# A change to a kernel

A Trainium2 kernel in raw Bass. Each change is traced through the code before it is run; then its result is given, and at the end why.

## The inputs

From the reference program:

~~~python
D_MODEL = 1024
BATCH = 1
SEQ = 1024
DEPTH = 1
DEC_BATCH = 8
DEC_SEQ = 4
PAST_LEN = 2048
PAGE_SIZE = 128
N_HEADS = 8
HEAD_DIM = 64
ATT_WIDTH = N_HEADS * HEAD_DIM
CONV_GROUPS = 8
CONV_GROUP_CH = 64
CONV_CH = CONV_GROUPS * CONV_GROUP_CH
CONV_WIDTH = 3
D_FF = 4 * D_MODEL
Q_BLOCK = 128
EPS = 1e-6
N_MOD = 6
SB_SCALE = 1.0 / math.sqrt(HEAD_DIM)
SB_BIAS_INIT = -8.0
IN_SPLITS = (ATT_WIDTH,) * 3 + (CONV_CH,) * 3 + (D_MODEL,) * 2
IN_WIDTH = sum(IN_SPLITS)
IN_OFFSETS = np.cumsum(IN_SPLITS)[:-1].tolist()
kernel_name = "stickbreak_shortconv_gated_hybrid_step"
_drawn_inputs = setup_inputs
def setup_inputs(seed: int = 0) -> dict:
    key = jax.random.key(seed)
    ks = jax.random.split(key, 24)
    n_pages = PAST_LEN // PAGE_SIZE
    n_used = DEC_BATCH * n_pages
    n_phys = n_used + max(1, n_used // 4)
    f32 = jnp.float32
    nrm = lambda k, s, scale: jax.random.normal(k, s, f32) * scale
    page_table = jax.random.permutation(ks[7], n_phys)[:n_used].reshape(DEC_BATCH, n_pages).astype(jnp.int32)
    return {
        "x_prompt": nrm(ks[0], (BATCH, SEQ, D_MODEL), 1.0),
        "x_sample": nrm(ks[1], (DEC_BATCH, DEC_SEQ, D_MODEL), 1.0),
        "c_prompt": nrm(ks[2], (BATCH, D_MODEL), 1.0),
        "c_sample": nrm(ks[3], (DEC_BATCH, D_MODEL), 1.0),
        "cache_k": nrm(ks[4], (DEPTH, n_phys, PAGE_SIZE, N_HEADS, HEAD_DIM), 1.0),
        "cache_v": nrm(ks[5], (DEPTH, n_phys, PAGE_SIZE, N_HEADS, HEAD_DIM), 1.0),
        "state_conv": nrm(ks[6], (DEPTH, DEC_BATCH, CONV_WIDTH - 1, CONV_CH), 1.0),
        "page_table": page_table,
        "rms_g1": 1.0 + nrm(ks[8], (DEPTH, D_MODEL), 0.02),
        "rms_g2": 1.0 + nrm(ks[9], (DEPTH, D_MODEL), 0.02),
        "w_ada": nrm(ks[10], (DEPTH, D_MODEL, N_MOD * D_MODEL), 0.2 * D_MODEL ** -0.5),
        "b_ada": nrm(ks[11], (DEPTH, N_MOD * D_MODEL), 0.01),
        "w_in": nrm(ks[12], (DEPTH, D_MODEL, IN_WIDTH), D_MODEL ** -0.5),
        "q_norm_g": 1.0 + nrm(ks[13], (DEPTH, HEAD_DIM), 0.02),
        "k_norm_g": 1.0 + nrm(ks[14], (DEPTH, HEAD_DIM), 0.02),
        "sb_bias": SB_BIAS_INIT + nrm(ks[22], (DEPTH, N_HEADS), 0.1),
        "conv_w": nrm(ks[15], (DEPTH, CONV_WIDTH, CONV_CH), CONV_WIDTH ** -0.5),
        "conv_b": nrm(ks[16], (DEPTH, CONV_CH), 0.01),
        "w_att_out": nrm(ks[17], (DEPTH, ATT_WIDTH, D_MODEL), ATT_WIDTH ** -0.5),
        "w_conv_out": nrm(ks[18], (DEPTH, CONV_CH, D_MODEL), CONV_CH ** -0.5),
        "w_o": nrm(ks[19], (DEPTH, D_MODEL, D_MODEL), D_MODEL ** -0.5),
        "w_mlp1": nrm(ks[20], (DEPTH, D_MODEL, D_FF), D_MODEL ** -0.5),
        "w_mlp2": nrm(ks[21], (DEPTH, D_FF, D_MODEL), D_FF ** -0.5),
    }
def setup_inputs(seed=0):
    import zlib
    import numpy as np
    out = dict(_drawn_inputs(seed))
    spreads = {}
    factors = {'cache_k': 8.0,
     'cache_v': 8.0,
     'rms_g2': 8.0,
     'b_ada': 2.856,
     'q_norm_g': 8.0,
     'k_norm_g': 2.93,
     'sb_bias': 8.0,
     'conv_b': 64.0,
     'w_att_out': 8.0,
     'state_conv': 5.905}
    for name, (base, spread) in spreads.items():
        noise = np.random.default_rng([zlib.crc32(name.encode()), seed]).standard_normal(out[name].shape)
        drawn = base * np.exp(spread * noise) if base else spread * noise
        out[name] = __import__('jax').numpy.asarray(drawn.astype(out[name].dtype))
    for name, factor in factors.items():
        out[name] = (out[name] * factor).astype(out[name].dtype)
    return out
~~~

## The kernel

This version passes the check below. Parts that the changes do not touch are left out, as marked.

~~~python
from contextlib import ExitStack
from collections import namedtuple
import numpy as np
import concourse.bass as bass
from concourse import mybir
F32 = mybir.dt.float32
F32R = mybir.dt.float32r
I32 = mybir.dt.int32
ALU = mybir.AluOpType
ACT = mybir.ActivationFunctionType
ds = bass.ds
P = 128
D = 1024
SEQ = 1024
DEC_B = 8
DEC_T = 4
NS = DEC_B * DEC_T
T = SEQ + NS
NCH = 3
CH = T // NCH
LASTP = SEQ - 2 * CH
HD = 64
# ... lines 23 to 25 left out
CONV = 512
CB = CONV // P
FF = 4096
DB = D // P
PAGES = 16
# ... lines 31 to 35 left out
GRP = 4
SCALE = 1.0 / float(np.sqrt(HD))
SMALL = {}
_at = 0
for _n, _w in (("cT", 72), ("b_ada", 48), ("g1", 8), ("g2", 8), ("conv_w", 12), ("conv_b", 4), ("gq", 1), ("gk", 1),
               ("bias8", 8), ("biasrow", 1), ("hist", 64)):
    SMALL[_n] = (_at, _at + _w)
    _at += _w
N_SMALL = _at
# ... lines 45 to 57 stand in the diff
        out += [("m1", f), ("m2", f - 1)]
    return out + [("m2", FFG - 1)]
class Plan:
    def __init__(self):
        self.where = []
# ... lines 63 to 66 left out
        for cb in range(CB):
# ... lines 68 to 70 left out
        self.merge0 = len(self.where)
        self.where += [W_MERGE + b for b in range(DB)]
        self.wo0 = len(self.where)
        self.where += [W_WO + b for b in range(DB)]
        self.mlp0 = len(self.where)
        self.m1_unit, self.m2_unit = {}, {}
        for kind, f in mlp_order():
# ... lines 78 to 86 left out
    def add(self, kind, u, c, eng, banks):
        n = len(self.groups)
        bank = banks[(n - self.base) % len(banks)]
        self.groups.append(Group(kind, u, c, bank, eng, self.counts[eng] + 1, self.held.get(bank)))
        self.counts[eng] += 1
        self.held[bank] = (eng, self.counts[eng])
        for x in u if isinstance(u, tuple) else (u,):
            self.end[x] = n + 1
# ... lines 95 to 97 left out
    def build(self):
# ... lines 99 to 110 left out
        for i in range(16):
            for c in range(NCH):
# ... lines 113 to 129 stand in the diff
                if f == 0:
                    order = [(q, c) for c in range(NCH) for q in (0, 1)] + [(q, c) for q in (2, 3) for c in range(NCH)]
# ... lines 132 to 135 left out
            else:
                for q in range(4):
                    for m in (0, 1):
                        for c in range(NCH):
                            self.add("m2", self.m2_unit[f, q], (f, q, m, c), "d", b5)
# ... lines 141 to 146 stand in the diff
STEPS = []
for _p in range(NPAIR):
    for _i in range(8):
        for _c in range((8 - _i + 3) // 4):
            _n = min(512, SEQ - P * _i - 512 * _c)
            STEPS.append(Step(_p, _i, _c, _n, P * _i + 512 * _c + _n == SEQ))
NSTEP = len(STEPS)
ITEMS = [(g, j) for g in (0, 1) for j in range(-1, PAGES)]
# ... lines 155 to 161 stand in the diff
    for k in range(TICKS):
# ... lines 163 to 171 left out
        if k in ITEM_AT and m > 1:
            TURN_AT[k] = m - 2
        elif m == NITEM and m - 1 not in TURN_AT.values():
# ... lines 175 to 180 stand in the diff
ticks()
SLOTS = ("scores", "dense_a", "sturn", "sscore", "turn", "dense_b", "ada", "av", "sav")
# ... lines 183 to 197 left out
    late = [("dense", u) for u in range(40, len(PLAN.where))]
    return out + [(a, b) for _, a, b in sorted(middle)] + late
RAW = raw_order()
RAW_OF = {x: i for i, x in enumerate(RAW)}
NRAW = 3
ADA_ORDER = [m for kind, m in RAW if kind == "ada"]
ADA_NTH = {m: i for i, m in enumerate(ADA_ORDER)}
# ... lines 205 to 212 left out
KV = kv_order()
KV_OF = {x[:2]: i for i, x in enumerate(KV)}
NKV = 3
def load_order():
    first = RAW_OF["dense", 14]
    late = RAW_OF["dense", 40]
# ... lines 219 to 230 left out
def program(nc, a):
    ctx = ExitStack()
    with ctx:
        here = [1152]
        def put(name, shape, dt, at=None):
            size = int(np.prod(shape[1:])) * 4
            if at is None:
                at = here[0]
                here[0] += (size + 31) // 32 * 32
            assert at + size <= 229344, (name, at + size)
            return nc.alloc_sbuf_tensor_at(name, shape, dt, offset=at)
        small = put("small", [P, N_SMALL], F32)
# ... lines 243 to 249 stand in the diff
        zero = put("zero", [P, 1], F32)
        eps = put("eps", [P, 1], F32)
        raw = [put(f"raw{s}", [P, 1024], F32) for s in range(NRAW)]
        wh = [put(f"wh{s}", [P, 1024], F32R) for s in (0, 1)]
        wl = [put(f"wl{s}", [P, 1024], F32R) for s in (0, 1)]
        act8 = put("act8", [P, DB, T], F32)
# ... lines 256 to 258 left out
        W = here[0]
        top = [W]
        def inw(name, shape, dt, at=None):
            if at is None:
                at = top[0]
                top[0] += (int(np.prod(shape[1:])) * 4 + 31) // 32 * 32
            return put(name, shape, dt, at=at)
# ... lines 266 to 278 left out
        gt = [inw(f"gt{s}", [P, T], F32) for s in (0, 1)]
        up_at = top[0]
        up = inw("up", [P, SEQ + 2], F32)
        us = inw("us", [P, DEC_B, 6], F32)
# ... lines 283 to 290 left out
        qrs = [inw(f"qrs{s}", [P, CH], F32, at=at_at + 1408 * (2 + s)) for s in (0, 1)]
        oyH = inw("oyH", [P, DB, T], F32R, at=W)
# ... lines 293 to 298 stand in the diff
        sc = [inw(f"sc{s}", [P, CH], F32) for s in range(3)]
        sq = [inw(f"sq{s}", [P, CH], F32) for s in (0, 1)]
        rst2 = inw("rst2", [P, T], F32)
        hs2 = inw("hs2", [P, DB, NS], F32)
        smp = [inw(f"smp{s}", [P, NS], F32) for s in (0, 1)]
        mixH = put("mixH", [P, DB, T], F32R, at=hid0)
        mixL = put("mixL", [P, DB, T], F32R, at=hid0 + 4 * DB * T)
# ... lines 306 to 312 stand in the diff
            return small[:, b + lo:e if hi is None else b + hi]
        def tb(name, rows=P, lo=0, hi=None):
            b, e = TABLES[name]
            return tables[0:rows, b + lo:e if hi is None else b + hi]
        ident = tb("ident")
        gate_dram = nc.dram_tensor("gate_scratch", (16, P, T), F32).ap()
# ... lines 319 to 331 stand in the diff
            return slice(c * CH, (c + 1) * CH)
        samp = slice(SEQ, T)
        QK_N = 24
        V0 = PLAN.phase["v"][0]
        MERGE0, WO0, MLP0 = (PLAN.phase[n][0] for n in ("merge", "wo", "mlp"))
# ... lines 337 to 339 left out
        def _(sp):
# ... lines 341 to 385 left out
            def load_gates(b):
                if b < 4:
                    sp.wait_ge(S["split_lo"], 2 * NCH)
                else:
                    sp.wait_ge(S["mix_lo"], NCH * (b - 3))
# ... lines 391 to 397 stand in the diff
            for b in range(4):
# ... lines 399 to 418 left out
        def _(pool):
            steps = [0]
            def mark(inst):
                inst.then_inc(S["pool_step"], 1)
                steps[0] += 1
# ... lines 424 to 429 stand in the diff
                i = RAW_OF["dense", u]
                free = PLAN.free_at(u)
                if free:
                    pool.wait_ge(S["dense_done"], free)
                pool.wait_ge(S[f"raw_in{i % NRAW}"], 16 * (i // NRAW + 1))
                src = raw[i % NRAW]
                mark(pool.tensor_tensor(wh[u % 2][:, :], src[:, :], zero[:, 0:1].to_broadcast([P, 1024]), ALU.add))
                pool.wait_ge(S["pool_step"], steps[0])
                pool.tensor_tensor(wl[u % 2][:, :], src[:, :], wh[u % 2][:, :].bitcast(F32), ALU.subtract)\
                    .then_inc(S["split"], 1)
# ... lines 440 to 448 left out
                pool.tensor_tensor(wvL[:, :, n], src, wvH[:, :, n].bitcast(F32), ALU.subtract).then_inc(S["split"], 1)
# ... lines 450 to 468 left out
            ends = {PLAN.free_at(u): u for u in range(14, 42)}
            for k in range(TICKS):
# ... lines 471 to 474 left out
                if k in ITEM_AT:
# ... lines 476 to 482 stand in the diff
            pe.wait_ge(S["small_in"], 48)
            pe.wait_ge(S["consts"], 1)
# ... lines 485 to 488 left out
            def three(out, triples, halfway=None):
                n, end = 0, 3 * len(triples) - 1
                for xh, xl, yh, yl in triples:
                    for x, y in ((xh, yh), (xl, yh), (xh, yl)):
                        mm = pe.matmul(out, x, y, start=n == 0, stop=n == end)
# ... lines 494 to 500 left out
            def dense(g, src_h, src_l, kts=range(DB), halfway=None):
                u, c = GROUPS[g].u, GROUPS[g].c
                pe.wait_ge(S["split"], u + 1)
                release(g)
                three(bank[GROUPS[g].bank][:, 0:CH],
                      [(*wcols(u, kt), src_h[:, kt, chunk(c)], src_l[:, kt, chunk(c)]) for kt in kts], halfway)\
                    .then_inc(S["dense_done"], 1)
            def ada(m, out):
# ... lines 509 to 516 stand in the diff
                    mm = pe.matmul(bank[c][:, 0:CH], ones[:, :], sqx[b % 2][:, chunk(c)], start=b == 0, stop=b == DB - 1)
                mm.then_inc(S["rms_done"], 1)
            pe.wait_ge(S["c_ready"], 1)
            def first_units(kt):
                pe.wait_ge(S["h_lo"], kt + 1)
                pe.wait_ge(S["h_sample"], kt + 1)
                for g in range(6):
                    u, c = GROUPS[g].u, GROUPS[g].c
                    out = bank[GROUPS[g].bank][:, 0:CH]
                    x, xl = wcols(u, kt)
                    pe.matmul(out, x, hH[:, kt, chunk(c)], start=kt == 0, stop=False)
                    pe.matmul(out, xl, hH[:, kt, chunk(c)], start=False, stop=False)
                    mm = pe.matmul(out, x, hL[:, kt, chunk(c)], start=False, stop=kt == DB - 1)
                    if kt == DB - 1:
                        mm.then_inc(S["dense_done"], 1)
            pe.wait_ge(S["split"], 2)
            for kt in range(DB):
# ... lines 534 to 544 stand in the diff
                if g >= 2:
                    pe.wait_ge(S["qk_rs"], g - 1)
                if g < 2:
                    pe.wait_ge(S["mods_done"], 16)
# ... lines 549 to 566 left out
            def scores(k):
                st = STEPS[k]
                for h in (0, 1):
                    half = slice(HD * h, HD * h + HD)
                    if k:
                        pe.wait_ge(S["beta_done"], 2 * (k - 1) + h + 1)
# ... lines 573 to 579 stand in the diff
            def turn(k):
                st = STEPS[k]
                for h in (0, 1):
# ... lines 583 to 588 left out
                    for j in range(st.n // P):
                        mm = pe.transpose(bank[4 + h][:, j * P:(j + 1) * P], beta[x % 4][:, 1 + j * P:1 + (j + 1) * P], ident)
                    mm.then_inc(S["at_done"], 1)
            def values(k):
# ... lines 593 to 605 stand in the diff
                    pe.wait_ge(S["qb_ready"], 1)
                pe.wait_ge(S["beta_done"], min(2 * k + 1, 2 * NSTEP))
# ... lines 608 to 641 left out
            def gather(g):
# ... lines 643 to 645 left out
                for p in range(NPAIR):
                    mm = pe.matmul(g_ps[:, 16 * p:16 * p + 16], osel[:, p * P:(p + 1) * P], tb("selG"), start=True, stop=True)
                mm.then_inc(S["s_g"], 1)
            for k in range(TICKS):
                if k < NSTEP:
# ... lines 651 to 656 stand in the diff
                    sample_scores(ITEM_AT[k], k)
# ... lines 658 to 672 left out
            for g in range(MERGE0, WO0):
                c = GROUPS[g].c
                if g < MERGE0 + 2 * NCH:
                    pe.wait_ge(S["split_lo"], 2 * c + (1 if GROUPS[g].kind == "ya" else 2))
                dense(g, oyH, oyL, kts=range(4) if GROUPS[g].kind == "ya" else range(4, 8))
            def rms2(n):
                b, c = GROUPS[WO0 + n].u - PLAN.wo0, GROUPS[WO0 + n].c
# ... lines 680 to 700 stand in the diff
                        pe.wait_ge(S["hid_lo"], 12 * (f + 1))
                    u = GROUPS[g].u
                    pe.wait_ge(S["split"], u + 1)
# ... lines 704 to 708 left out
        def _(act):
            steps = [0]
            def mark(inst):
                inst.then_inc(S["act_step"], 1)
                steps[0] += 1
            def own():
# ... lines 715 to 723 stand in the diff
                    act.wait_ge(S["rms_done"], b - 1)
                act.activation(sqx[b % 2][:, :], xt[:, b, :], ACT.Square).then_inc(S["squares"], 1)
            act.wait_ge(S["rms_done"], DB)
# ... lines 727 to 770 left out
            def probability(k):
                st = STEPS[k]
                for h in (0, 1):
# ... lines 774 to 777 left out
                    act.activation(beta[x % 4][:, 1:st.n + 1], bank[2 + h][:, 0:st.n], ACT.Sigmoid,
                                   bias=sm("bias8", 2 * st.p + h, 2 * st.p + h + 1), scale=SCALE).then_inc(S["beta_done"], 1)
            def sample_probability(m):
                n = NS if ITEMS[m][1] < 0 else PAGE
                act.wait_ge(S["s_z"], m + 1)
                if m >= 2:
# ... lines 784 to 790 stand in the diff
                if kind == "hc":
                    act.wait_ge(S["dense_done"], g + 1)
                    act.activation(gt[0][:, chunk(c)], ps, ACT.Copy).then_inc(S["bank_act"], 1)
                elif kind == "gate":
                    n = u - 24
                    if c == 0 and n >= 2:
                        act.wait_ge(S[f"spill{n % 2}"], 16 * (n // 2 + (CB if n % 2 else 0)))
                    if c == 0 and n == 1:
                        act.wait_ge(S["spill1"], 16 * CB)
                    act.wait_ge(S["dense_done"], g + 1)
# ... lines 801 to 806 stand in the diff
                if what == "gate":
                    act.wait_ge(S["bank_act"], GROUPS[g].at)
                    act.dma_start(gate_dram[n], gt[n % 2][:, :]).then_inc(S[f"spill{n % 2}"], 16)
# ... lines 810 to 812 left out
            def split_hi(c):
                act.wait_ge(S["o_out"], 8 * NPAIR)
                act.wait_ge(S["s_o"], 2)
                act.activation(oyH[:, 0:NPAIR, chunk(c)], act8[:, 0:NPAIR, chunk(c)], ACT.Copy).then_inc(S["split_hi"], 1)
                act.wait_ge(S["yc_in"], 16 * CB)
                act.activation(oyH[:, NPAIR:DB, chunk(c)], act8[:, NPAIR:DB, chunk(c)], ACT.Copy).then_inc(S["split_hi"], 1)
            for k in range(TICKS):
                if k < NSTEP:
# ... lines 821 to 842 stand in the diff
                b, c = GROUPS[WO0 + n].u - PLAN.wo0, GROUPS[WO0 + n].c
                act.wait_ge(S["x1_done"], n + 1)
                if n >= 2:
# ... lines 846 to 872 stand in the diff
                    f, q, c = GROUPS[g].c
                    act.wait_ge(S["dense_done"], g + 1)
# ... lines 875 to 881 left out
        def _(dve):
            steps = [0]
            ts, tt, stt, cp = dve.tensor_scalar, dve.tensor_tensor, dve.scalar_tensor_tensor, dve.tensor_copy
            def mark(inst):
                inst.then_inc(S["dve_step"], 1)
                steps[0] += 1
            def own():
                dve.wait_ge(S["dve_step"], steps[0])
            def f(t):
                return t.bitcast(F32)
            def per_sequence(col):
                return mods[:, col, 1:9].unsqueeze(2).to_broadcast([P, DEC_B, DEC_T])
            def by_sequence(t):
# ... lines 895 to 906 stand in the diff
                    ts(mods[:, m, :], ps, x, gain, ALU.add, ALU.mult).then_inc(S["mods_done"], 1)
# ... lines 908 to 913 stand in the diff
                dve.wait_ge(S["mods_done"], 2 * b + 2)
                x, t = xt[:, b, 0:SEQ], hs[b % 2]
                stt(x, x, mods[:, DB + b, 0:1], rst[:, 0:SEQ], ALU.mult, ALU.mult).then_inc(S["scaled"], 1)
# ... lines 917 to 1023 left out
                    .then_inc(S["s_o"], 1)
            def convolve(cb):
# ... lines 1026 to 1048 stand in the diff
                cb = (u - 12) // 3
                if kind == "C":
                    dve.wait_ge(S["dense_done"], g + 1)
                    dve.wait_ge(S["bank_act"], GROUPS[g - NCH].at)
                    if c < NCH - 1:
                        tt(up[:, chunk(c)], ps, gt[0][:, chunk(c)], ALU.mult).then_inc(S["bank_dve"], 1)
                        return
                    mark(cp(us[:, :, 4:6], sm("hist", 16 * cb, 16 * cb + 16).rearrange("p (b j) -> p b j", j=2)))
# ... lines 1057 to 1065 stand in the diff
                    if c == NCH - 1:
                        dve.wait_ge(S["bank_dve"], GROUPS[g].at)
                        dve.sem_inc(S["yc_ready"], 1)
            def split_lo(c):
                for n, blocks in enumerate((slice(0, NPAIR), slice(NPAIR, DB))):
                    dve.wait_ge(S["split_hi"], 2 * c + n + 1)
                    tt(oyL[:, blocks, chunk(c)], act8[:, blocks, chunk(c)], f(oyH[:, blocks, chunk(c)]), ALU.subtract)\
                        .then_inc(S["split_lo"], 1)
# ... lines 1074 to 1091 stand in the diff
                    sample_out(TURN_AT[k] // (PAGES + 1))
                    sample_gathered(TURN_AT[k] // (PAGES + 1))
# ... lines 1094 to 1100 stand in the diff
                    g = MERGE0 + 2 * n + part
                    x = act8[:, 2 * (b % 4) + part, chunk(c)]
                    dve.wait_ge(S["dense_done"], g + 1)
                    tt(x, bank[GROUPS[g].bank][:, 0:CH], x, ALU.mult).then_inc(S["bank_dve"], 1)
                dve.wait_ge(S["bank_dve"], GROUPS[MERGE0 + 2 * n + 1].at)
# ... lines 1106 to 1112 stand in the diff
            for n in range(NCH * DB):
                merged(n)
# ... lines 1115 to 1117 left out
            def gated_add(g, col, b, c, before, done=None):
                ps = bank[GROUPS[g].bank]
# ... lines 1120 to 1136 left out
            def add_wo(n):
                g = WO0 + n
                b, c = GROUPS[g].u - PLAN.wo0, GROUPS[g].c
                dve.wait_ge(S[f"x_in{b}"], 32)
                gated_add(g, 16 + b, b, c, evictions("wo", "d"), S["x1_done"] if c == 2 else None)
# ... lines 1142 to 1154 stand in the diff
                    def sample_mods(m0):
                        return mods[:, m0:m0 + DB, 1:9].unsqueeze(3).to_broadcast([P, DB, DEC_B, DEC_T])
                    by_b = hs2[:, :, :].rearrange("p k (b t) -> p k b t", b=DEC_B)
                    mark(tt(hs2[:, :, :], act8[:, :, samp], rst2[:, samp].unsqueeze(1).to_broadcast([P, DB, NS]), ALU.mult))
                    own()
# ... lines 1160 to 1182 stand in the diff
                    fg, q, c = GROUPS[g].c
                    dve.wait_ge(S["bank_act"], GROUPS[g].at)
# ... lines 1185 to 1207 left out
def lay(x):
# ... lines 1209 to 1227 left out
    def table(name):
        b, e = TABLES[name]
        return tables[:, b:e]
# ... lines 1231 to 1235 left out
    for g in (0, 1):
        valid = (new[None, :] // 4 == GRP * g + r[:, None] // 32) & (new[None, :] % 4 > r[:, None] % 4)
# ... lines 1238 to 1243 stand in the diff
    weights = np.concatenate([columns(x["w_ada"][0]), columns(x["w_in"][0]), merge, columns(x["w_o"][0]),
# ... lines 1245 to 1258 left out
    tail = res["out_tail"].transpose(1, 0, 2).reshape(CONV, 18).T
# ... lines 1260 to 1278 left out
~~~

## The check

Each version is built for the chip and then run in the instruction-level simulator with its race detector on. The run must end, and the outputs must be finite and agree with the reference within bounds. A version can fail by a data race, a semaphore race, a deadlock, NaN or inf, wrong values, a read of memory that it has not written, or a refusal by the build. The simulator fills memory that was never written with NaN and refuses most reads of bytes that still belong to an earlier tile. The race detector takes semaphore waits and drains, with what follows from them, as order. Queue order serves between TensorE's matmuls and transposes, except in the row-tile case below; on another engine it does not order a compute instruction's write after an earlier compute instruction's read, whatever the distance. It also counts as data races, when nothing orders them, two engines on one PSUM bank and 32-partition quadrant, reads included; two matmuls from different row tiles of one tiling mode into one bank and quadrant; and two Pool instructions in which different Q7 cores both read or both write the same 16 partitions, the cores being counted from each operand's start partition. A wait on an engine's compute instruction covers its earlier compute instructions. Most reads of SBUF or PSUM bytes last written under another tensor's name are refused, padding included.

## Change 1, to the kernel above

~~~diff
--- before.py
+++ after.py
@@ -45,13 +45,19 @@
 TABLES = {}
 _at = 0
 for _n, _w in (("ident", 128), ("headones", 128), ("scanmask", 513), ("trikeys", 128), ("newkeep", 66), ("newvalid", 256),
-               ("selG", 16), ("headrow", 8)):
+               ("selG", 16), ("headrow", 8), ("sel9", 9)):
     TABLES[_n] = (_at, _at + _w)
     _at += _w
 N_TABLES = _at
 W_ADA, W_IN, W_MERGE, W_WO, W_M1, W_M2 = 0, 48, 88, 96, 104, 136
 N_UNITS = 168
 Group = namedtuple("Group", "kind u c bank eng at before")
+def by_chunks(blocks):
+    return [(b, c) for c in range(NCH) for b in blocks]
+def by_blocks(blocks):
+    return [(b, c) for b in blocks for c in range(NCH)]
+MERGE_ORDER = by_blocks(range(6)) + by_chunks((6, 7))
+WO_ORDER = by_chunks((0, 1)) + by_blocks(range(2, 6)) + by_chunks((6, 7))
 def mlp_order():
     out = [("m1", 0)]
     for f in range(1, FFG):
@@ -113,17 +119,12 @@
                 self.add("gate", 24 + i, c, "a", (0, 1))
         b5 = (0, 1, 2, 3, 4)
         self.start("merge")
-        for b in range(DB):
-            for c in range(NCH):
-                self.add("ya", self.merge0 + b, c, "d", b5)
-                self.add("yb", self.merge0 + b, c, "d", b5)
+        for b, c in MERGE_ORDER:
+            self.add("ya", self.merge0 + b, c, "d", b5)
+            self.add("yb", self.merge0 + b, c, "d", b5)
         self.start("wo")
-        for b in range(6):
-            for c in range(NCH):
-                self.add("wo", self.wo0 + b, c, "d", b5)
-        for c in range(NCH):
-            for b in (6, 7):
-                self.add("wo", self.wo0 + b, c, "d", b5)
+        for b, c in WO_ORDER:
+            self.add("wo", self.wo0 + b, c, "d", b5)
         self.start("mlp")
         for kind, f in mlp_order():
             if kind == "m1":
@@ -141,6 +142,11 @@
     def free_at(self, u):
         before = u - 6 if u in (12, 13) else u - 2
         return self.end[before] if before >= 0 else 0
+SC_NTH = {}
+for _c in range(NCH):
+    for _b in range(DB if _c == 1 else 5):
+        SC_NTH[_c, _b] = len(SC_NTH)
+SC_SLOT = {_x: _n % 3 for _x, _n in SC_NTH.items()}
 PLAN = Plan()
 GROUPS = PLAN.groups
 Step = namedtuple("Step", "p i c n final")
@@ -155,7 +161,7 @@
 NITEM = len(ITEMS)
 TICKS = 51
 MIX0 = PLAN.phase["mix"][0]
-DENSE_A, DENSE_B, ITEM_AT, TURN_AT, ADA_AT = {}, {}, {}, {}, {}
+DENSE_A, DENSE_B, ITEM_AT, TURN_AT, ADA_AT, ADA_TURN_AT = {}, {}, {}, {}, {}, {}
 def ticks():
     g, m, n = MIX0, 0, 16
     end = PLAN.phase["merge"][0]
@@ -175,6 +181,7 @@
             TURN_AT[k] = m - 1
         if k % 3 != 0 and n < 48:
             ADA_AT[k] = n
+            ADA_TURN_AT[k + 1] = n
             n += 1
     assert g == end and m == NITEM and n == 48, (g, end, m, n)
     assert sorted(TURN_AT.values()) == list(range(NITEM)), TURN_AT
@@ -243,7 +250,8 @@
         tables = put("tables", [P, N_TABLES], F32)
         ones = put("ones", [P, P], F32)
         mods = put("mods", [P, NMOD * DB, 9], F32)
-        cT = put("cT", [P, DB, 9], F32)
+        cT = put("cT", [P, DB, 32], F32)
+        ada_y = [put(f"ada_y{s}", [P, P], F32) for s in (0, 1)]
         b1 = put("b1", [P, 16], F32)
         tail = put("tail", [P, CB, 18], F32)
         pages = put("pages", [1, DEC_B * PAGES], I32)
@@ -293,6 +301,7 @@
         oyL = inw("oyL", [P, DB, T], F32R, at=W + 4 * DB * T)
         h2H = inw("h2H", [P, DB, T], F32R, at=W)
         h2L = inw("h2L", [P, DB, T], F32R, at=W + 4 * DB * T)
+        h2f = inw("h2f", [P, DB, T], F32, at=W + 4 * DB * T)
         top[0] = W + 8 * DB * T
         rel = [inw(f"rel{s}", [P, CH], F32) for s in (0, 1)]
         rsq = [inw(f"rsq{s}", [P, CH], F32) for s in (0, 1)]
@@ -306,7 +315,7 @@
         hidH = [put(f"hidH{s}", [P, 4, T], F32R, at=hid0 + 32 * T * s) for s in (0, 1)]
         hidL = [put(f"hidL{s}", [P, 4, T], F32R, at=hid0 + 32 * T * s + 16 * T) for s in (0, 1)]
         bank = [ctx.enter_context(nc.psum_tensor(f"bank{b}", [P, 512], F32)) for b in range(8)]
-        sz_ps, ada_ps, st_ps, o_ps = bank[2][:, 0:P], bank[3][:, 0:9], bank[4][:, 0:P], bank[6][:, 0:P]
+        sz_ps, ada_ps, st_ps, o_ps = bank[2][:, 0:P], bank[3][:, 0:P], bank[4][:, 0:P], bank[6][:, 0:P]
         O_ps, g_ps = bank[7], bank[7][:, 0:64]
         def sm(name, lo=0, hi=None):
             b, e = SMALL[name]
@@ -319,13 +328,13 @@
         yc_dram = nc.dram_tensor("yc_scratch", (CB, P, T), F32).ap()
         S = {n: ctx.enter_context(nc.semaphore(n)) for n in """
             small_in x_in0 x_in1 x_in2 x_in3 x_in4 x_in5 x_in6 x_in7 consts raw_in0 raw_in1 raw_in2 split pool_step wv_done
-            csig c_ready squares rms_done rstd dense_done bank_dve bank_act dve_step act_step
+            csig c_ready ada_copied ada_turned conv_first squares rms_done rstd dense_done bank_dve bank_act dve_step act_step
             ada_done mods_done scaled h_hi h_lo h_sample qk_sq qk_sum qk_rs qk_ready kout vout
             z_done beta_done scan_done a_done at_done at_out av_done o_out
             qb_ready s_z s_beta s_scan s_a s_t s_at s_av s_osel s_g s_o
             kv_in0 kv_in1 kv_in2 spill0 spill1 conv_ready yc_ready tail_ready tail_out
             yc_in split_hi split_lo gate_in0 gate_in1 gate_in2 gate_in3 t1_done mix_add mix_hi mix_lo
-            x1_done squares2 rms2_done rstd2 scaled2 h2_hi h2_lo hid_hi hid_lo y_ready y_out
+            x1_done squares2 rms2_done rstd2 scaled2 h2_hi h2_lo p_scaled p_hi p_lo hid_hi hid_lo y_ready y_out
         """.split()}
         block = ctx.enter_context(nc.Block())
         def chunk(c):
@@ -391,7 +400,7 @@
                 for part in (0, 1):
                     sp.dma_start(act8[:, 2 * (b % 4) + part, :], gate_dram[2 * b + part]).then_inc(S[f"gate_in{b % 4}"], 16)
             def load_x(b):
-                sp.wait_ge(S["mix_lo"], NCH * (5 + b // 2))
+                sp.wait_ge(S["mix_lo"], (15, 18, 24, 24)[b // 2])
                 sp.dma_start(act8[:, b, :], a["xT"][:, b, :]).then_inc(S[f"x_in{b}"], 16)
             sp.wait_ge(S["spill0"], 16 * 8)
             sp.wait_ge(S["spill1"], 16 * (CB + 8))
@@ -424,6 +433,7 @@
             mark(pool.memset(zero[:, :], 0.0))
             mark(pool.memset(eps[:, :], EPS))
             mark(pool.memset(ones[:, :], 1.0))
+            mark(pool.memset(cT[:, :, :], 0.0))
             pool.wait_ge(S["pool_step"], steps[0])
             pool.sem_inc(S["consts"], 1)
             def split(u):
@@ -476,7 +486,24 @@
                     sample_a(ITEM_AT[k])
                 if k in DENSE_B and DENSE_B[k] + 1 in ends:
                     split(ends[DENSE_B[k] + 1])
-            for u in range(42, len(PLAN.where)):
+            def second_scaled(c):
+                cols = slice(c * CH, c * CH + (CH if c < 2 else LASTP))
+                pool.wait_ge(S["rstd2"], c + 1)
+                pool.wait_ge(S["x1_done"], 20 + 2 * c)
+                for b in (5, 6, 7):
+                    pool.tensor_tensor(h2f[:, b, cols], act8[:, b, cols], rst2[:, cols], ALU.mult)\
+                        .then_inc(S["p_scaled"], 1)
+                for b in (5, 6, 7):
+                    pool.wait_ge(S["p_hi"], (3 if c else 0) + b - 4)
+                    pool.tensor_tensor(h2L[:, b, cols], h2f[:, b, cols], h2H[:, b, cols].bitcast(F32), ALU.subtract)\
+                        .then_inc(S["p_lo"], 1)
+            for u in range(42, PLAN.mlp0):
+                split(u)
+            second_scaled(0)
+            split(PLAN.mlp0)
+            split(PLAN.mlp0 + 1)
+            second_scaled(2)
+            for u in range(PLAN.mlp0 + 2, len(PLAN.where)):
                 split(u)
         @block.tensor
         def _(pe):
@@ -509,8 +536,14 @@
                 i = RAW_OF["ada", m]
                 pe.wait_ge(S[f"raw_in{i % NRAW}"], 16 * (i // NRAW + 1))
                 for kt in range(DB):
-                    mm = pe.matmul(out, raw[i % NRAW][:, kt * P:(kt + 1) * P], cT[:, kt, :], start=kt == 0, stop=kt == DB - 1)
+                    at = 32 * (kt % 4)
+                    mm = pe.matmul(out[at:at + 32, :], cT[:, kt, :], raw[i % NRAW][:, kt * P:(kt + 1) * P],
+                                   start=kt < 4, stop=kt >= 4, tile_position=(0, at))
                 mm.then_inc(S["ada_done"], 1)
+            def ada_turn(m, out):
+                n = ADA_NTH[m]
+                pe.wait_ge(S["ada_copied"], n + 1)
+                pe.matmul(out[:, 0:9], ada_y[n % 2][:, :], tb("sel9"), start=True, stop=True).then_inc(S["ada_turned"], 1)
             for b in range(DB):
                 pe.wait_ge(S["squares"], b + 1)
                 for c in range(NCH):
@@ -534,11 +567,13 @@
                 for m in (kt, DB + kt):
                     if kt:
                         pe.wait_ge(S["mods_done"], ADA_NTH[m] - 1)
-                    ada(m, bank[6 + m // DB][:, 0:9])
+                    ada(m, bank[6 + m // DB][:, 0:P])
                 if kt == 0:
                     pe.wait_ge(S["rstd"], NCH)
-                    continue
-                first_units(kt - 1)
+                else:
+                    first_units(kt - 1)
+                for m in (kt, DB + kt):
+                    ada_turn(m, bank[6 + m // DB])
             first_units(DB - 1)
             def head_sums(g):
                 pe.wait_ge(S["qk_sq"], g + 1)
@@ -573,7 +608,9 @@
                     if h == 0 and k - 1 in ITEM_AT:
                         pe.wait_ge(S["s_beta"], ITEM_AT[k - 1] + 1)
                     if h == 1 and k - 1 in ADA_AT:
-                        pe.wait_ge(S["mods_done"], ADA_NTH[ADA_AT[k - 1]] + 1)
+                        pe.wait_ge(S["ada_copied"], ADA_NTH[ADA_AT[k - 1]] + 1)
+                    if h == 1 and k - 1 in ADA_TURN_AT:
+                        pe.wait_ge(S["mods_done"], ADA_NTH[ADA_TURN_AT[k - 1]] + 1)
                     at = P * st.i + 512 * st.c
                     pe.matmul(bank[2 + h][:, 0:st.n], act8[half, st.p, P * st.i:P * st.i + P],
                               act8[half, NPAIR + st.p, at:at + st.n], start=True, stop=True).then_inc(S["z_done"], 1)
@@ -593,13 +630,14 @@
                 st = STEPS[k]
                 if st.c == 0 and k:
                     pe.wait_ge(S["o_out"], 8 * st.p + st.i)
-                for h in (0, 1):
-                    pe.wait_ge(S["at_out"], 2 * k + h + 1)
-                    head = slice((2 * st.p + h) * HD, (2 * st.p + h + 1) * HD)
-                    for j in range(st.n // P):
+                pe.wait_ge(S["at_out"], 2 * k + 2)
+                for j in range(st.n // P):
+                    for h in (0, 1):
+                        head = slice((2 * st.p + h) * HD, (2 * st.p + h + 1) * HD)
                         mm = pe.matmul(o_ps[HD * h:HD * h + HD, :], vsb[:, st.i + 4 * st.c + j, head], AT[h][:, j * P:(j + 1) * P],
                                        start=st.c == 0 and j == 0, stop=st.final and j == st.n // P - 1)
-                    mm.then_inc(S["av_done"], 1)
+                        if j == st.n // P - 1:
+                            mm.then_inc(S["av_done"], 1)
             def sample_scores(m, k):
                 g, j = ITEMS[m]
                 if m == 0:
@@ -651,6 +689,9 @@
                     scores(k)
                 if k in DENSE_A:
                     dense(DENSE_A[k], hH, hL)
+                if k in ADA_TURN_AT:
+                    pe.wait_ge(S["beta_done"], min(2 * k + 2, 2 * NSTEP))
+                    ada_turn(ADA_TURN_AT[k], ada_ps)
                 if k in TURN_AT:
                     sample_turn(TURN_AT[k], k)
                 if k in ITEM_AT:
@@ -680,21 +721,29 @@
                 pe.wait_ge(S["squares2"], n + 1)
                 pe.matmul(bank[5 + c][:, 0:CH], ones[:, :], sq[n % 2][:, :], start=b == 0, stop=b == DB - 1)\
                     .then_inc(S["rms2_done"], 1)
-            pe.wait_ge(S["mix_lo"], NCH * DB)
+            def sums_during(n):
+                for x in {21: (), 22: (), 23: (20, 21)}.get(n, (n - 1,) if n else ()):
+                    rms2(x)
             pe.wait_ge(S["s_o"], 2)
             for n in range(QK_N):
-                dense(WO0 + n, mixH, mixL, halfway=(lambda n=n: rms2(n - 1)) if n else None)
+                if n < 6:
+                    pe.wait_ge(S["mix_lo"], 20 + 2 * WO_ORDER[n][1])
+                dense(WO0 + n, mixH, mixL, halfway=lambda n=n: sums_during(n))
+            def last_sums():
+                rms2(22)
+                rms2(23)
             for g in range(MLP0, len(GROUPS)):
                 if GROUPS[g].kind == "m1":
                     f, q, c = GROUPS[g].c
                     if f == 0:
-                        pe.wait_ge(S["h2_lo"], DB * (c + 1) + (c == NCH - 1))
+                        pe.wait_ge(S["h2_lo"], (5, 13, 19)[c])
+                        pe.wait_ge(S["p_lo"], (3, 3, 6)[c])
                     u = GROUPS[g].u
                     pe.wait_ge(S["split"], u + 1)
                     release(g)
                     three(bank[GROUPS[g].bank][:, 0:CH],
                           [(*wcols(u, kt), h2H[:, kt, chunk(c)], h2L[:, kt, chunk(c)]) for kt in range(DB)],
-                          (lambda: rms2(QK_N - 1)) if g == MLP0 else None).then_inc(S["dense_done"], 1)
+                          last_sums if g == MLP0 else None).then_inc(S["dense_done"], 1)
                 else:
                     f, q, m, c = GROUPS[g].c
                     if q == m == c == 0:
@@ -715,9 +764,9 @@
                 act.wait_ge(S["act_step"], steps[0])
             act.preload_act_table_set("sigmoid_and_others")
             act.wait_ge(S["small_in"], 48)
-            act.activation(cT[:, :, :].rearrange("p k c -> p (k c)"), sm("cT"), ACT.Sigmoid).then_inc(S["csig"], 1)
+            act.wait_ge(S["consts"], 1)
+            act.activation(cT[:, :, 0:9], sm("cT").rearrange("p (k c) -> p k c", k=DB), ACT.Sigmoid).then_inc(S["csig"], 1)
             act.preload_act_table_set("natural_log_exp_and_others")
-            act.wait_ge(S["consts"], 1)
             for b in range(DB):
                 act.wait_ge(S[f"x_in{b}"], 16)
                 if b >= 2:
@@ -784,7 +833,15 @@
                     act.wait_ge(S["s_t"], m - 1)
                 act.activation(sbeta[m % 2][:, 1:n + 1], sz_ps[:, 0:n], ACT.Sigmoid, bias=sm("biasrow"), scale=SCALE)\
                     .then_inc(S["s_beta"], 1)
-            spills = {}
+            spills, firsts = {}, {}
+            def convolve_first(cb, g):
+                w, bias = sm("conv_w", cb, cb + 1), sm("conv_b", cb, cb + 1)
+                if cb:
+                    act.wait_ge(S["spill1"], 16 * cb)
+                act.wait_ge(S["bank_dve"], GROUPS[g].at)
+                act.activation(gt[1][:, 0:SEQ], up[:, 2:SEQ + 2], ACT.Identity, scale=w, bias=bias).then_inc(S["conv_first"], 1)
+                act.activation(gt[1][:, samp].rearrange("p (b t) -> p b t", b=DEC_B), us[:, :, 2:6], ACT.Identity, scale=w, bias=bias)\
+                    .then_inc(S["conv_first"], 1)
             def evict(g, k):
                 kind, u, c = GROUPS[g].kind, GROUPS[g].u, GROUPS[g].c
                 ps = bank[GROUPS[g].bank][:, 0:CH]
@@ -801,6 +858,8 @@
                     act.activation(gt[n % 2][:, chunk(c)], ps, ACT.Sigmoid).then_inc(S["bank_act"], 1)
                     if c == NCH - 1:
                         spills[k + 1] = ("gate", n, g)
+                elif kind == "C" and c == NCH - 1:
+                    firsts[k if DENSE_A.get(k) == g else k + 1] = ((u - 12) // 3, g)
                 elif kind == "B" and c == NCH - 1:
                     spills[k + 1] = ("yc", (u - 12) // 3, g)
             def spill(what, n, g):
@@ -821,22 +880,24 @@
                     probability(k)
                 if k in spills:
                     spill(*spills[k])
+                if k in firsts:
+                    convolve_first(*firsts.pop(k))
+                if k > NSTEP:
+                    split_hi(k - NSTEP - 1)
                 if k in DENSE_A:
                     evict(DENSE_A[k], k)
                 if k in ITEM_AT:
                     sample_probability(ITEM_AT[k])
                 if k in DENSE_B:
                     evict(DENSE_B[k], k)
-                if k == NSTEP + 1:
-                    split_hi(0)
+                if k in firsts:
+                    convolve_first(*firsts.pop(k))
             spill(*spills[TICKS])
             act.wait_ge(S["tail_ready"], 1)
             act.dma_start(a["tail"], tail[:, :, :]).then_inc(S["tail_out"], 16)
-            split_hi(1)
             split_hi(2)
             act.preload_act_table_set("natural_log_exp_and_others")
-            for n in range(NCH * DB):
-                b, c = n // NCH, n % NCH
+            for n, (b, c) in enumerate(MERGE_ORDER):
                 act.wait_ge(S["mix_add"], n + 1)
                 act.activation(mixH[:, b, chunk(c)], act8[:, 2 * (b % 4), chunk(c)], ACT.Copy).then_inc(S["mix_hi"], 1)
             def square2(n):
@@ -846,27 +907,45 @@
                     act.wait_ge(S["rms2_done"], n - 1)
                 act.activation(sq[n % 2][:, :], act8[:, b, chunk(c)], ACT.Square).then_inc(S["squares2"], 1)
             def inverse2(c):
-                act.wait_ge(S["rms2_done"], 18 + 2 * c + 2)
+                act.wait_ge(S["rms2_done"], 20 + 2 * c)
                 mark(act.activation(rst2[:, chunk(c)], bank[5 + c][:, 0:CH], ACT.Ln, scale=1.0 / D, bias=eps[:, :]))
                 own()
                 act.activation(rst2[:, chunk(c)], rst2[:, chunk(c)], ACT.Exp, scale=-0.5).then_inc(S["rstd2"], 1)
-            def second_hi(c):
-                n = CH if c < 2 else LASTP
-                if c == 2:
-                    act.wait_ge(S["scaled2"], 17)
-                    act.activation(h2H[:, :, samp], hs2[:, :, :], ACT.Copy).then_inc(S["h2_hi"], 1)
-                for b in range(DB):
-                    x = DB * c + b
-                    act.wait_ge(S["scaled2"], x + 1 + (c == 2))
-                    act.activation(h2H[:, b, c * CH:c * CH + n], sc[x % 3][:, 0:n], ACT.Identity, bias=mods[:, 24 + b, 0:1])\
-                        .then_inc(S["h2_hi"], 1)
-            for n in range(18):
+            seen = [0]
+            def second_hi(c, blocks):
+                for b in blocks:
+                    seen[0] += 1
+                    act.wait_ge(S["scaled2"], seen[0])
+                    if b is None:
+                        act.activation(h2H[:, :, samp], hs2[:, :, :], ACT.Copy).then_inc(S["h2_hi"], 1)
+                        continue
+                    n = CH if c < 2 else LASTP
+                    act.activation(h2H[:, b, c * CH:c * CH + n], sc[SC_SLOT[c, b]][:, 0:n], ACT.Identity,
+                                   bias=mods[:, 24 + b, 0:1]).then_inc(S["h2_hi"], 1)
+            def second_pool(c):
+                cols = slice(c * CH, c * CH + (CH if c < 2 else LASTP))
+                for b in (5, 6, 7):
+                    x = h2f[:, b, cols]
+                    act.wait_ge(S["p_scaled"], (3 if c else 0) + b - 4)
+                    mark(act.activation(x, x, ACT.Identity, scale=mods[:, 32 + b, 0:1], bias=mods[:, 24 + b, 0:1]))
+                    own()
+                    act.activation(h2H[:, b, cols], x, ACT.Copy).then_inc(S["p_hi"], 1)
+            for n in range(20):
                 square2(n)
-            for c in range(NCH):
-                square2(18 + 2 * c)
-                square2(19 + 2 * c)
-                inverse2(c)
-                second_hi(c)
+            inverse2(0)
+            second_hi(0, range(2))
+            second_pool(0)
+            second_hi(0, range(2, 5))
+            for n in (20, 21, 22):
+                square2(n)
+            inverse2(1)
+            square2(23)
+            second_hi(1, range(5))
+            inverse2(2)
+            second_hi(1, range(5, DB))
+            second_hi(2, (None, 0, 1))
+            second_pool(2)
+            second_hi(2, range(2, 5))
             x = 0
             for g in range(MLP0, len(GROUPS)):
                 if GROUPS[g].kind == "m1":
@@ -895,12 +974,18 @@
                 return t.rearrange("p (b t) -> p b t", b=DEC_B)
             dve.wait_ge(S["small_in"], 48)
             dve.wait_ge(S["csig"], 1)
-            tt(cT[:, :, :], sm("cT").rearrange("p (k c) -> p k c", k=DB), cT[:, :, :], ALU.mult).then_inc(S["c_ready"], 1)
+            tt(cT[:, :, 0:9], sm("cT").rearrange("p (k c) -> p k c", k=DB), cT[:, :, 0:9], ALU.mult).then_inc(S["c_ready"], 1)
             mark(ts(b1[:, 0:8], sm("b_ada", 8, 16), 1.0, None, ALU.add))
             mark(ts(b1[:, 8:16], sm("b_ada", 32, 40), 1.0, None, ALU.add))
             own()
+            def ada_copy(m, ps):
+                n = ADA_NTH[m]
+                dve.wait_ge(S["ada_done"], n + 1)
+                if n >= 2:
+                    dve.wait_ge(S["ada_turned"], n - 1)
+                cp(ada_y[n % 2][:, :], ps).then_inc(S["ada_copied"], 1)
             def modulation(m, ps):
-                dve.wait_ge(S["ada_done"], ADA_NTH[m] + 1)
+                dve.wait_ge(S["ada_turned"], ADA_NTH[m] + 1)
                 if 8 <= m < 16 or 32 <= m < 40:
                     x = b1[:, m - 8:m - 7] if m < 16 else b1[:, m - 24:m - 23]
                     gain = sm("g1", m - 8, m - 7) if m < 16 else sm("g2", m - 32, m - 31)
@@ -908,6 +993,8 @@
                 else:
                     ts(mods[:, m, :], ps, sm("b_ada", m, m + 1), None, ALU.add).then_inc(S["mods_done"], 1)
             for b in range(DB):
+                for m in (b, DB + b):
+                    ada_copy(m, bank[6 + m // DB][:, 0:P])
                 for m in (b, DB + b):
                     modulation(m, bank[6 + m // DB][:, 0:9])
                 dve.wait_ge(S["rstd"], NCH)
@@ -1026,23 +1113,18 @@
                 def w(j):
                     return sm("conv_w", j * CB + cb, j * CB + cb + 1)
                 y, ys = gt[1][:, 0:SEQ], by_sequence(gt[1][:, samp])
-                if cb:
-                    dve.wait_ge(S["spill1"], 16 * cb)
-                own()
-                mark(cp(tail[:, cb, 0:2], up[:, 0:2]))
-                last = cp(tail[:, cb, 2:18].rearrange("p (b j) -> p b j", j=2), us[:, :, 0:2])
-                if cb == CB - 1:
-                    last.then_inc(S["tail_ready"], 1)
-                else:
-                    mark(last)
-                mark(ts(y, up[:, 2:SEQ + 2], w(0), sm("conv_b", cb, cb + 1), ALU.mult, ALU.add))
-                mark(ts(ys, us[:, :, 2:6], w(0), sm("conv_b", cb, cb + 1), ALU.mult, ALU.add))
-                own()
+                dve.wait_ge(S["conv_first"], 2 * cb + 2)
                 mark(stt(y, up[:, 1:SEQ + 1], w(1), y, ALU.mult, ALU.add))
                 mark(stt(ys, us[:, :, 1:5], w(1), ys, ALU.mult, ALU.add))
+                mark(cp(tail[:, cb, 0:2], up[:, 0:2]))
                 own()
                 mark(stt(y, up[:, 0:SEQ], w(2), y, ALU.mult, ALU.add))
                 mark(stt(ys, us[:, :, 0:4], w(2), ys, ALU.mult, ALU.add))
+                ends = cp(tail[:, cb, 2:18].rearrange("p (b j) -> p b j", j=2), us[:, :, 0:2])
+                if cb == CB - 1:
+                    ends.then_inc(S["tail_ready"], 1)
+                else:
+                    mark(ends)
             def evict(g):
                 kind, u, c = GROUPS[g].kind, GROUPS[g].u, GROUPS[g].c
                 ps = bank[GROUPS[g].bank][:, 0:CH]
@@ -1057,9 +1139,10 @@
                     mark(tt(up[:, c * CH:SEQ], ps[:, 0:LASTP], gt[0][:, c * CH:SEQ], ALU.mult))
                     tt(us[:, :, 0:4], by_sequence(ps[:, LASTP:CH]), by_sequence(gt[0][:, samp]), ALU.mult)\
                         .then_inc(S["bank_dve"], 1)
-                    dve.wait_ge(S["bank_dve"], GROUPS[g].at)
-                    convolve(cb)
                 elif kind == "B":
+                    if c == 0:
+                        dve.wait_ge(S["bank_dve"], GROUPS[g - 1].at)
+                        convolve(cb)
                     dve.wait_ge(S["dense_done"], g + 1)
                     own()
                     tt(gt[1][:, chunk(c)], ps, gt[1][:, chunk(c)], ALU.mult).then_inc(S["bank_dve"], 1)
@@ -1074,18 +1157,23 @@
             for k in range(TICKS):
                 if k < NSTEP:
                     keep_and_scan(k)
-                if k in DENSE_A:
+                late = k in DENSE_A and GROUPS[DENSE_A[k]].kind == "B" and GROUPS[DENSE_A[k]].c == 0
+                if k in DENSE_A and not late:
                     evict(DENSE_A[k])
+                if k in ADA_TURN_AT:
+                    modulation(ADA_TURN_AT[k], ada_ps[:, 0:9])
                 if k in TURN_AT:
                     sample_turned(TURN_AT[k])
                 if k in ITEM_AT:
                     sample_scan(ITEM_AT[k])
                 if 0 < k <= NSTEP:
                     turned(k - 1)
+                if late:
+                    evict(DENSE_A[k])
                 if k in DENSE_B:
                     evict(DENSE_B[k])
                 if k in ADA_AT:
-                    modulation(ADA_AT[k], ada_ps)
+                    ada_copy(ADA_AT[k], ada_ps)
                 if 0 < k <= NSTEP and STEPS[k - 1].final:
                     out_block(k - 1)
                 if k in TURN_AT and TURN_AT[k] in (PAGES, NITEM - 1):
@@ -1094,7 +1182,7 @@
             for c in range(NCH):
                 split_lo(c)
             def merged(n):
-                b, c = n // NCH, n % NCH
+                b, c = MERGE_ORDER[n]
                 if c == 0:
                     dve.wait_ge(S[f"gate_in{b % 4}"], 32 * (b // 4 + 1))
                 for part in (0, 1):
@@ -1106,7 +1194,7 @@
                 x = act8[:, 2 * (b % 4), chunk(c)]
                 tt(x, x, act8[:, 2 * (b % 4) + 1, chunk(c)], ALU.add).then_inc(S["mix_add"], 1)
             def merged_lo(n):
-                b, c = n // NCH, n % NCH
+                b, c = MERGE_ORDER[n]
                 dve.wait_ge(S["mix_hi"], n + 1)
                 tt(mixL[:, b, chunk(c)], act8[:, 2 * (b % 4), chunk(c)], f(mixH[:, b, chunk(c)]), ALU.subtract)\
                     .then_inc(S["mix_lo"], 1)
@@ -1142,13 +1230,16 @@
                 if c < 2:
                     dve.wait_ge(S["bank_dve"], GROUPS[g].at)
                     dve.sem_inc(S["x1_done"], 1)
-            def second_lo(k, c, n):
-                b = k % DB
-                dve.wait_ge(S["h2_hi"], k + 1 + (c == 2))
-                stt(h2L[:, b, c * CH:c * CH + n], sc[k % 3][:, 0:n], mods[:, 24 + b, 0:1], f(h2H[:, b, c * CH:c * CH + n]),
+            done = [0]
+            def second_lo(c, b, n):
+                cols = slice(c * CH, c * CH + n)
+                done[0] += 1
+                dve.wait_ge(S["h2_hi"], done[0])
+                stt(h2L[:, b, cols], sc[SC_SLOT[c, b]][:, 0:n], mods[:, 24 + b, 0:1], f(h2H[:, b, cols]),
                     ALU.add, ALU.subtract).then_inc(S["h2_lo"], 1)
             def second_norm(c):
                 n = CH if c < 2 else LASTP
+                cols = slice(c * CH, c * CH + n)
                 dve.wait_ge(S["rstd2"], c + 1)
                 dve.wait_ge(S["x1_done"], 20 + 2 * c)
                 if c == 2:
@@ -1160,23 +1251,25 @@
                     mark(tt(by_b, by_b, sample_mods(32), ALU.mult))
                     own()
                     tt(by_b, by_b, sample_mods(24), ALU.add).then_inc(S["scaled2"], 1)
-                    dve.wait_ge(S["h2_hi"], 17)
+                    done[0] += 1
+                    dve.wait_ge(S["h2_hi"], done[0])
                     tt(h2L[:, :, samp], hs2[:, :, :], f(h2H[:, :, samp]), ALU.subtract).then_inc(S["h2_lo"], 1)
-                for b in range(DB):
-                    k = DB * c + b
-                    if k >= 3:
-                        dve.wait_ge(S["h2_lo"], k - 2 + (c == 2))
-                    stt(sc[k % 3][:, 0:n], act8[:, b, c * CH:c * CH + n], mods[:, 32 + b, 0:1], rst2[:, c * CH:c * CH + n],
+                blocks = range(DB) if c == 1 else range(5)
+                for b in blocks:
+                    if SC_NTH[c, b] >= 3:
+                        dve.wait_ge(S["h2_lo"], SC_NTH[c, b] - 2 + (c == 2))
+                    stt(sc[SC_SLOT[c, b]][:, 0:n], act8[:, b, cols], mods[:, 32 + b, 0:1], rst2[:, cols],
                         ALU.mult, ALU.mult).then_inc(S["scaled2"], 1)
                     if b:
-                        second_lo(k - 1, c, n)
-                second_lo(DB * c + DB - 1, c, n)
-            for n in range(18):
+                        second_lo(c, b - 1, n)
+                second_lo(c, blocks[-1], n)
+            for n in range(20):
                 add_wo(n)
-            for c in range(NCH):
-                add_wo(18 + 2 * c)
-                add_wo(19 + 2 * c)
-                second_norm(c)
+            second_norm(0)
+            for n in range(20, 24):
+                add_wo(n)
+            second_norm(1)
+            second_norm(2)
             x = 0
             for g in range(MLP0, len(GROUPS)):
                 if GROUPS[g].kind == "m1":
@@ -1238,6 +1331,7 @@
         table("newkeep")[:, 33 * g + 1:33 * g + 33] = ~valid
         table("newvalid")[0:NS, P * g:P * g + P] = valid.T
     table("selG")[:] = (r[:, None] // 32 == np.arange(16)[None, :] // 4) & (r[:, None] % 4 == np.arange(16)[None, :] % 4)
+    table("sel9")[:] = r[:, None] % 32 == np.arange(9)[None, :]
     table("headrow")[:] = (r[:, None] // 4) % NH == np.arange(NH)[None, :]
     w2 = x["w_mlp2"][0].reshape(FFG, 4, P, 4, 256).transpose(0, 3, 2, 1, 4).reshape(4 * FFG, P, 1024)
     merge = np.concatenate([columns(x["w_att_out"][0]), columns(x["w_conv_out"][0])], 2)
~~~

### Trace

1. Hunks in order.
 - Tables gain `sel9` (9 columns). `MERGE_ORDER` and `WO_ORDER` re-order groups. `SC_SLOT` numbers the `sc` buffers. `ADA_TURN_AT[k+1]=n` is new.
 - SBUF: `cT` becomes [P,8,32]; `ada_y` is two [P,128] tiles; `h2f` aliases `h2L`. `ada_ps` widens to bank 3, 0:128.
 - Semaphores: `ada_copied`, `ada_turned`, `conv_first`, `p_scaled`, `p_hi`, `p_lo`.
 - SP: `load_x` thresholds. Pool: memset of `cT`, and `second_scaled`.
 - PE: `ada` with tile positions, `ada_turn`, `scores` waits, head-interleaved `values`, `sums_during`, new MLP waits.
 - ACT: `convolve_first`, earlier `split_hi`, `second_pool`. DVE: `ada_copy`, `late` evict, shorter `convolve`, `second_norm` over fewer blocks.

2. `ada` arithmetic. Stationary `cT[:, kt, :]` is [128,32], moving raw is [128,128], output `out[at:at+32,:]` with at = 0,32,64,96. kt 0..3 start one quadrant each; kt 4..7 accumulate there. The Trainium skill's PSUM page says `first_mm` clears bank × written quadrants, so four starts in one bank do not disturb each other. All share row tile 0. `ada_turn` takes `ada_y.T @ sel9`, with `r%32 == j`, summing the four quadrants into [128,9]. Values agree, and columns 9..31 of `cT` are zero from the memset, ordered to ACT by `consts`.

3. `ada_y` reuse. Copy n waits `ada_turned >= n-1`, so turn n-2 has read that slot. `ada_turn` waits `ada_copied >= n+1`. In the prologue, `mods_done >= ADA_NTH[m]-1` precedes the rewrite of banks 6 and 7. These counts close.

4. Bank 3 inside the ticks. `ADA_AT` holds k = 1,2,4,5,...,46,47; `ADA_TURN_AT` holds 2,3,5,6,...,47,48. At tick 2, `scores(2)` h=1 waits for `ada_copied` of tick 1's unit, then writes bank 3. `ada_turn(16)` waits `beta_done >= 6`, then writes bank 3, 0:9. DVE `modulation(16)` reads those columns after `ada_turned`. The same tick also holds `ADA_AT[2]=17`, whose eight matmuls write bank 3, 0:128. What makes them wait for modulation 16's read?

5. The new `mods_done` wait stands in `scores(k)` for `k - 1 in ADA_TURN_AT`, so it runs at tick 3, after `ada(17)`. `ada` itself waits only `raw_in`. The previous scheme was safe here because `scores(k)` waited for `mods_done` of the preceding tick, so nothing further was needed before `ada` for the modulation read. Now `scores(2)` covers only the copy. The call site of `ada` is among the left-out lines and unaltered.

6. Indirect order, at ticks k ≡ 2 mod 3. DVE runs `keep_and_scan(k)`, evict, `modulation`, then `sample_turned` and `turned(k-1)`. A PE wait on either of the last two would cover the read. `values(k-1)` waits `at_out`, yet `SLOTS` lists "ada" before "av", and DVE copies in that order also. `turn(k-1)` shares bank 4 with `st_ps`, so a tick with `TURN_AT` plausibly waits for `sample_turned`; a tick without one has no visible DVE wait after `modulation`. The second dense group's release concerns bank 0 or 1, and the earlier work on it.

7. Does every k ≡ 2 tick hold a sample turn? 34 items lie in 51 ticks, and the last turn needs a tick after the last item. A two-in-three rota leaving that room skips k ≡ 2. The deciding condition is left out, so this is likely rather than shown. Tick 2 onward would then have a DVE read and PE writes of one bank unordered. The finding stands as a strong suspicion of a PSUM race.

8. ACT `split_hi(0)` now runs at k = 49 before `sample_probability` there; previously it followed. It waits `s_o >= 2`, which needs turn 33 and thus item 33. If `ITEM_AT` holds 49, ACT waits for its own later instruction: a deadlock. If item 33 is at 48 or earlier, with turn 33 at 49, it closes. The schedule is unseen, and this is later in the run than step 7.

9. Convolution. C with c=2 on DVE raises `bank_dve`; ACT waits it and reads `up` and `us`; DVE waits `conv_first >= 2cb+2`. If C is first group and B second in one tick, ACT runs `convolve_first` first or after its evicts, needing nothing from B. The next C overwrites `up` after `own()` in B's evict, which covers the marked reads. No cycle appears.

10. `values`: heads write partitions 0..63 and 64..127, different quadrants, so interleaved start flags do not clear each other. The wait of `2k+2` covers both heads.

11. WO order: `mix_lo` is 18 after six blocks, then 20, 22, 24 per chunk, matching `20 + 2*c`. `load_x` thresholds 15 and 18 cover blocks 4 and 5; 24 covers the rest. `sums_during(23)` runs sums 20 and 21; `last_sums` runs 22 and 23. `square2(22)` waits 21, met halfway in dense 23, whose bank needs only add 18. No loop.

12. Second norm: `p_lo` targets 3,3,6 and `h2_lo` 5,13,19 equal 5, 5+8, 13+1+5. Chunk 0's DVE waits and Pool's `p_hi` thresholds 1..3 and 4..6 match ACT's order. `h2f` and `h2L` are two names for the same bytes: Pool subtracts in place and writes the whole column range that PE reads; samples and other ranges are written as `h2L` by DVE. Closed.

13. Weighing. The arithmetic and second-norm counts hold. The uncovered bank 3 reuse, from tick 2 on, would be met first; the ACT order at tick 49 is second. Both rest partly on unseen schedule lines, so a pass remains possible. The forecast is a data race in bank 3 between the modulation read and the next unit's matmuls.

Verdict before the run: it fails with a data race (chance of passing: 40 in 100).

### Result

The version passed the check. It also gave the right result on a Trainium2 chip.

## Why change 1 passed

A near version failed with a data race:

~~~text
PsumBankConflict: PSUM bank conflict (core 0): Activation READ(bank5) and the earlier PE WRITE(bank5) both use PSUM bank 5, partitions 0-31, and nothing orders them: the earlier instruction is PE instruction #5765 and engine Activation is only synchronized with PE instructions through #5764.
Prior Instruction I-12354 :  PE Matmult wait:S[squares2]>=20 out=[dt.float32@bank5_set:[[512, 128], [1, 352]]] in=[dt.float32@sq1_122_set:[[352, 128], [1, 352]], dt.float32@ones_51_set:[[128, 128], [1, 128]]] start_tensor_calc=False stop_tensor_calc=True tile_size=(128, 128) tile_position=(0, 0)  update:S[rms2_done]++1
[cut]
~~~

From that version to this one:

~~~diff
--- before.py
+++ after.py
@@ -723,5 +723,5 @@
                     .then_inc(S["rms2_done"], 1)
             def sums_during(n):
-                for x in {20: (18, 19), 21: (), 22: (), 23: (20, 21)}.get(n, (n - 1,) if n else ()):
+                for x in {21: (), 22: (), 23: (20, 21)}.get(n, (n - 1,) if n else ()):
                     rms2(x)
             pe.wait_ge(S["s_o"], 2)
~~~

What the near version broke is the count of RMS sums behind `inverse2`. `WO_ORDER` makes entries 18 and 19 blocks 6 and 7 of chunk 0, so sums 0 to 19 complete chunk 0 in bank 5.

`sums_during` now runs sums 0 to 19 at n = 1 to 20, none at 21 and 22, then 20 and 21 at 23. `last_sums` runs 22 and 23. Each sum runs once, so `act.wait_ge(S["rms2_done"], 20 + 2 * c)` at 20, 22 and 24 is met exactly when chunks 0, 1 and 2 are complete.

The near version had `20: (18, 19)`, while n = 19 already ran sum 18 by the default `(n - 1,)`. Sum 18 ran twice. The 20th increment was the repeat, and sum 19 became the 21st. The message fits: the PE write waits `squares2>=20`, reads `sq1`, has `stop_tensor_calc=True` and writes bank 5, which is sum 19. Activation was synchronized one instruction short, through #5764. The reader is likely the `Ln` in `inverse2(0)`.

The rule, from the check and the PSUM page, is that two engines on one bank and quadrant must be ordered. The repeat also added block 6's squares twice.

The trace in hindsight. Step 7 went wrong. "A two-in-three rota leaving that room skips k ≡ 2" follows from no printed line: 34 items in 51 ticks does not say which ticks are skipped. Step 6 had found that a sample turn likely covers the read of `modulation`, since `sample_turned` comes after it on DVE, `st_ps` shares bank 4 with `turn`, and `SLOTS` puts "turn" before "ada". An unproved gap should not have carried the forecast. The passing run reported no race on bank 3; which wait orders the pair is not printed.

Step 8's second fault is not in this version either: the run ended, so `split_hi(0)` at k = 49 did not wait on its own later work.

Step 11 listed who runs sums 20 to 23 and closed with "No loop". It never tallied sums 0 to 19 or tested `20 + 2 * c` in `inverse2` against them. The printed dictionary and its default, with `last_sums`, give that tally: 24 increments, each sum once.

To carry over. When a change reschedules increments through a table with a default case, list every trip, confirm each item runs exactly once, and match each cumulative wait to the last write it must cover.
